# A change to a kernel

A Trainium2 kernel in Tile. Each change is traced through the code before it is run; then its result is given, and at the end why.

## The inputs

From the reference program:

~~~python
D_MODEL = 1024
BATCH = 1
SEQ = 512
DEPTH = 2
CHUNK = 64
Q_BLOCK = 128
N_A = DEPTH // 2
N_B = DEPTH - N_A
ALPHA = (2.0 * DEPTH) ** 0.25
BETA = (8.0 * DEPTH) ** -0.25
A_HEAD_DIM = 64
A_HEADS = D_MODEL // A_HEAD_DIM
LORA_W = 64
LORA_A = 64
LORA_G = 128
GN_EPS = 64e-5
B_HEAD_DIM = 64
B_HEADS = D_MODEL // (2 * B_HEAD_DIM)
SUBLN_EPS = 1e-5
REL_BUCKETS = 32
REL_MAX_DIST = 128
D_FF = 4 * D_MODEL
LN_EPS = 1e-5
kernel_name = "rwkv7_diffattn_yoco_deepnorm"
_drawn_inputs = setup_inputs
def setup_inputs(seed: int = 0) -> dict:
    key = jax.random.key(seed)
    ks = iter(jax.random.split(key, 40))
    d = D_MODEL
    f32 = jnp.float32
    def nrm(shape, s):
        return jax.random.normal(next(ks), shape, f32) * s
    x = jax.random.normal(next(ks), (BATCH, SEQ, d), f32)
    a_mu = jax.random.uniform(next(ks), (N_A, 6, d), f32)
    a_w_r = nrm((N_A, d, d), d ** -0.5)
    a_w_k = nrm((N_A, d, d), d ** -0.5)
    a_w_v = nrm((N_A, d, d), BETA * d ** -0.5)
    a_w_o = nrm((N_A, d, d), BETA * d ** -0.5)
    a_w0 = jax.random.uniform(next(ks), (N_A, d), f32, -6.0, 1.0)
    a_w1 = nrm((N_A, d, LORA_W), d ** -0.5)
    a_w2 = nrm((N_A, LORA_W, d), 0.5 * LORA_W ** -0.5)
    a_a0 = nrm((N_A, d), 0.1)
    a_a1 = nrm((N_A, d, LORA_A), d ** -0.5)
    a_a2 = nrm((N_A, LORA_A, d), 0.5 * LORA_A ** -0.5)
    a_g1 = nrm((N_A, d, LORA_G), d ** -0.5)
    a_g2 = nrm((N_A, LORA_G, d), LORA_G ** -0.5)
    a_k_k = 0.85 + nrm((N_A, d), 0.05)
    a_k_a = 1.0 + nrm((N_A, d), 0.05)
    a_r_k = nrm((N_A, A_HEADS, A_HEAD_DIM), 0.1)
    a_lnx_g = 1.0 + nrm((N_A, d), 0.05)
    a_lnx_b = nrm((N_A, d), 0.01)
    b_w_kv = jnp.concatenate([nrm((d, d), d ** -0.5), nrm((d, d), BETA * d ** -0.5)], axis=1)
    b_w_q = nrm((N_B, d, d), d ** -0.5)
    b_lam = nrm((N_B, 4, B_HEAD_DIM), 0.1)
    b_subln_g = 1.0 + nrm((N_B, 2 * B_HEAD_DIM), 0.05)
    b_w_o = nrm((N_B, d, d), BETA * d ** -0.5)
    rel_bias = nrm((REL_BUCKETS, B_HEADS), 0.5)
    mlp_w1 = nrm((DEPTH, d, D_FF), BETA * d ** -0.5)
    mlp_w2 = nrm((DEPTH, D_FF, d), BETA * D_FF ** -0.5)
    ln_g = 1.0 + nrm((DEPTH, 2, d), 0.05)
    ln_b = nrm((DEPTH, 2, d), 0.01)
    return {"x": x, "a_mu": a_mu, "a_w_r": a_w_r, "a_w_k": a_w_k, "a_w_v": a_w_v,
            "a_w_o": a_w_o, "a_w0": a_w0, "a_w1": a_w1, "a_w2": a_w2, "a_a0": a_a0,
            "a_a1": a_a1, "a_a2": a_a2, "a_g1": a_g1, "a_g2": a_g2, "a_k_k": a_k_k,
            "a_k_a": a_k_a, "a_r_k": a_r_k, "a_lnx_g": a_lnx_g, "a_lnx_b": a_lnx_b,
            "b_w_kv": b_w_kv, "b_w_q": b_w_q, "b_lam": b_lam, "b_subln_g": b_subln_g,
            "b_w_o": b_w_o, "rel_bias": rel_bias, "mlp_w1": mlp_w1, "mlp_w2": mlp_w2,
            "ln_g": ln_g, "ln_b": ln_b}
def setup_inputs(seed=0):
    import zlib
    import numpy as np
    out = dict(_drawn_inputs(seed))
    spreads = {}
    factors = {'a_w1': 8.0,
     'a_w2': 8.0,
     'a_a0': 6.934,
     'a_k_k': 20.461,
     'a_k_a': 5.46,
     'a_lnx_g': 5.964,
     'a_lnx_b': 34.443,
     'b_lam': 8.0,
     'b_subln_g': 4.683}
    for name, (base, spread) in spreads.items():
        noise = np.random.default_rng([zlib.crc32(name.encode()), seed]).standard_normal(out[name].shape)
        drawn = base * np.exp(spread * noise) if base else spread * noise
        out[name] = __import__('jax').numpy.asarray(drawn.astype(out[name].dtype))
    for name, factor in factors.items():
        out[name] = (out[name] * factor).astype(out[name].dtype)
    return out
~~~

## The kernel

This version passes the check below. Parts that the changes do not touch are left out, as marked.

~~~python
import math
from contextlib import ExitStack
import concourse.bass as bass
import concourse.tile as tile
from concourse import mybir
from concourse._compat import with_exitstack
F32 = mybir.dt.float32
F32R = mybir.dt.float32r
I32 = mybir.dt.int32
AF = mybir.ActivationFunctionType
ALU = mybir.AluOpType
AX = mybir.AxisListType
PSUM = bass.MemoryType.PSUM
DRAM = bass.MemoryType.DRAM
P = 128
D = 1024
T = 512
NT = T // P
NK = D // P
CH = 64
NCH = T // CH
HD = 64
NPAIR = 8
WCOL = 256
# ... lines 25 to 30 left out
SCALE = HD ** -0.5
# ... lines 32 to 35 left out
C_B2 = 384
C_SM = 386
C_J = 898
NCST = 898 + 128
V_MU, V_W0, V_A0, V_KK, V_KA, V_RK, V_LG, V_LB = 0, 6, 7, 8, 9, 10, 11, 12
NVEC = 13
class Trunk:
    def __init__(self, ctx, tc, a):
        self.ctx, self.tc, self.nc, self.a = ctx, tc, tc.nc, a
        self.n = 0
    def pool(self, name, bufs=1, side=None, space=None, ctx=None):
        kw = {}
        if side is not None:
            kw["side"] = side
        if space is not None:
            kw["space"] = space
        if space is None:
            kw["reuse_waits"] = "tile"
        return (ctx or self.ctx).enter_context(self.tc.tile_pool(name=name, bufs=bufs, **kw))
    def t(self, pool, tag, shape, dt=F32, bufs=None):
        self.n += 1
        kw = {} if bufs is None else {"bufs": bufs}
        return pool.tile(list(shape), dt, tag=tag, name=f"{tag}_{self.n}", **kw)
    def mul(self, eng, out, in0, in1):
        return eng.tensor_tensor(out=out, in0=in0, in1=in1, op=ALU.mult)
    def rsqrt(self, pool, tag, v, shape, bufs=4):
        nc = self.nc
        y = self.t(pool, tag, shape, bufs=bufs)
        w = self.t(pool, tag, shape, bufs=bufs)
        nc.vector.tensor_scalar(out=y.bitcast(I32), in0=v.bitcast(I32), scalar1=-0.5,
                                scalar2=1597463007.0, op0=ALU.mult, op1=ALU.add)
        for _ in range(3):
            nc.vector.tensor_tensor(out=w, in0=y, in1=y, op=ALU.mult)
            nc.vector.scalar_tensor_tensor(out=w, in0=w, scalar=-0.5, in1=v, op0=ALU.mult, op1=ALU.mult)
            nc.vector.scalar_tensor_tensor(out=y, in0=w, scalar=1.5, in1=y, op0=ALU.add, op1=ALU.mult)
        return y
    def split(self, hi, lo, src, lo_eng=None):
        self.nc.scalar.copy(out=hi, in_=src)
        (lo_eng or self.nc.vector).tensor_tensor(out=lo, in0=src, in1=hi, op=ALU.subtract)
    def weight(self, src, lo_eng=None):
        hi = self.t(self.wp, "whi", [P, NK, WCOL], F32R)
        lo = self.t(self.wp, "wlo", [P, NK, WCOL], F32R)
        h = NK // 2
        for i in range(2):
            s = self.t(self.ws, "wst", [P, h, WCOL])
            self.nc.sync.dma_start(out=s.rearrange("p k c -> p (k c)"), in_=src[:, i * h * WCOL:(i + 1) * h * WCOL])
            self.split(hi[:, i * h:(i + 1) * h], lo[:, i * h:(i + 1) * h], s, lo_eng)
        return hi, lo
    def mm3(self, ps, lhs, rhs, first, last):
        (lh, ll), (rh, rl) = lhs, rhs
        mm = self.nc.tensor.matmul
        mm(ps, lh, rh, start=first, stop=False)
        mm(ps, lh, rl, start=False, stop=False)
        mm(ps, ll, rh, start=False, stop=last)
    def dbg(self, name, ap):
        d = self.a.get("dbg", {})
        if name in d:
            self.nc.sync.dma_start(out=d[name], in_=ap)
    def setup(self):
        nc, a = self.nc, self.a
        cp = self.pool("const")
        self.cp = cp
        self.cst = self.t(cp, "cst", [P, NCST])
        self.cv = self.t(cp, "cv", [P, NVEC, NK])
        nc.sync.dma_start(out=self.cv, in_=a["cvec"])
        nc.sync.dma_start(out=self.cst, in_=a["cst"])
        self.ident = self.cst[:, C_ID:C_ID + P]
        self.dr = self.pool("dr", space=DRAM)
    def wunit(self, src, kh, lo_eng=None):
# ... lines 105 to 113 stand in the diff
        V, S, G, PE = nc.vector, nc.scalar, nc.gpsimd, nc.tensor
        cst, cv = self.cst, self.cv
        self.kD = self.t(self.dr, "kD", [NPAIR, P, T])
# ... lines 117 to 122 stand in the diff
        self.psA = self.ctx.enter_context(tc.tile_pool(name="psA", bufs=2, space=PSUM))
        psA = self.psA
        with ExitStack() as ph:
            psE = self.pool("psE", 2, space=PSUM, ctx=ph)
            psB = self.pool("psB", 4, space=PSUM, ctx=ph)
            lp = self.pool("lora", 1, ctx=ph)
            ip = self.pool("inv", 1, ctx=ph)
# ... lines 130 to 138 stand in the diff
            cka = self.t(lp, "cka", [P, NK])
            V.tensor_scalar(out=cka, in0=cv[:, V_KA, :], scalar1=-1.0, scalar2=1.0, op0=ALU.mult, op1=ALU.add)
            nka = self.t(lp, "nka", [P, NK])
            V.tensor_scalar_mul(nka, cv[:, V_KA, :], -1.0)
# ... lines 143 to 156 stand in the diff
                nc.sync.dma_start(out=xt[:, 2 * c:2 * c + 2, 1:T + 1], in_=a["xT"][:, 2 * c:2 * c + 2, :])
                nc.sync.dma_start(out=l1[:, 2 * c:2 * c + 2, :], in_=a["l1"][:, 2 * c:2 * c + 2, :])
# ... lines 159 to 183 stand in the diff
                    self.split(his[c], los[c], tmp)
                return his, los
            def proj_T(m, src):
                ps = [self.t(psA, "a", [P, T]) for _ in range(2)]
                for kh in range(2):
                    w = self.wunit(src, kh, G)
                    for h in range(2):
                        for k in range(4):
                            kk = 4 * kh + k
                            self.mm3(ps[h], tuple(z[:, k, h * P:(h + 1) * P] for z in w), (m[0][kk], m[1][kk]),
                                     kk == 0, kk == NK - 1)
                return ps
            mk = mix(2)
            pss = self.t(psB, "ch", [P, T])
# ... lines 198 to 218 stand in the diff
                ps = [self.t(psA, "a", [P, 2, WCOL]) for _ in range(2)]
                for kh in range(2):
                    w = self.wunit(a["wv"][g], kh, G)
                    for tt in range(NT):
                        for k in range(4):
                            kk = 4 * kh + k
# ... lines 225 to 239 stand in the diff
                g, q = p // 2, p % 2
                if q == 0:
                    start(g)
                gd = grp[g]
                gd[q] = el[p]
                self.amat(psE, q, gd)
                for half in range(2):
                    r0 = 64 * q + 32 * half
# ... lines 248 to 265 stand in the diff
            amat(1)
# ... lines 267 to 300 stand in the diff
        self.acc = [self.t(rp, f"acc{i}", [P, D]) for i in range(NT)]
        self.xh = [self.t(rp, f"xh{i}", [P, 4, T], F32R) for i in range(2)]
        self.xl = [self.t(rp, f"xl{i}", [P, 4, T], F32R) for i in range(2)]
        for i in range(NT):
            nc.sync.dma_start(out=self.acc[i], in_=a["x"][i * P:(i + 1) * P, :])
        with ExitStack() as ph:
            yp = self.pool("yT", 1, ctx=ph)
            yhi, ylo = [], []
            for p in range(NPAIR):
                yt = self.t(yp, "yt", [P, NT, P], bufs=3)
                nc.sync.dma_start(out=yt.rearrange("p a b -> p (a b)"), in_=self.yD[p])
                hi = self.t(yp, "yh", [P, NT, P], F32R, bufs=NPAIR)
                lo = self.t(yp, "yl", [P, NT, P], F32R, bufs=NPAIR)
                self.split(hi, lo, yt)
                yhi.append(hi)
                ylo.append(lo)
            self.outproj(a["wo"], yhi, ylo)
        self.ln(0)
    def amat(self, psA, q, gd):
        nc, cst = self.nc, self.cst
        PE = nc.tensor
        d = gd[q]
        ru, rv = slice(64 * q, 64 * q + 64), slice(64 - 64 * q, 128 - 64 * q)
        ra = gd["ra"][q]
        nat = gd["nat"][:, q]
        mask = cst[:, C_MASK:C_MASK + P].unsqueeze(1).to_broadcast([P, 4, P])
        for h in range(2):
            hs = slice(64 * h, 64 * h + 64)
            nc.sync.dma_start(out=ra[ru, h], in_=d["ar"][hs].rearrange("p c a t -> p c (a t)"))
            nc.sync.dma_start(out=gd["pc"][ru, h], in_=d["pc"][hs])
            for b in range(2):
                ps = self.t(psA, "e", [P, 4, P])
                cs = slice(4 * b, 4 * b + 4)
                for c in range(4):
                    PE.matmul(ps[:, c, :], d["bk"][hs, 4 * b + c].rearrange("p a t -> p (a t)"),
                              d["ar"][hs, 4 * b + c].rearrange("p a t -> p (a t)"), start=True, stop=True)
                nc.vector.tensor_tensor(out=gd["ab"][ru, h, cs, :], in0=ps[ru], in1=mask[ru], op=ALU.mult)
                nc.scalar.copy(out=ra[rv, h, cs, :], in_=ps[rv])
                self.mul(nc.gpsimd, ra[rv, h, cs, :], ra[rv, h, cs, :], mask[rv])
        for b in range(2):
            ps = self.t(psA, "e", [P, 4, P])
# ... lines 342 to 363 stand in the diff
        for s in range(31):
            n, m = 31 - s, s // 2 + 1
            tm = self.t(ip, "gtm", [P, 144], bufs=2)
            tmv = tm[:, 0:m * n].rearrange("p (i t) -> p i t", t=n)
            gv = GU[:, 0:m, s + 1:32]
            V.tensor_tensor(out=tmv, in0=GU[:, 0:m, s:s + 1].to_broadcast([P, m, n]),
                            in1=NU[:, s:s + 1, s + 1:32].to_broadcast([P, m, n]), op=ALU.mult)
# ... lines 371 to 397 stand in the diff
        cs = sg
        V.tensor_tensor_scan(cs, cst[:, C_SM:C_SM + T], sg, 0.0, ALU.mult, ALU.add)
# ... lines 400 to 409 stand in the diff
        V.scalar_tensor_tensor(out=rnb, in0=k32, scalar=nkk[:, p:p + 1], in1=rnb, op0=ALU.mult, op1=ALU.mult)
        ar = self.t(ep, "ar", [P, NCH, 2, CH], bufs=1)
        self.mul(G, ar[:, :, 0, :], c3(rnb), E1[:, :, 0:CH])
        bk = self.t(ep, "bk", [P, NCH, 2, CH], bufs=1)
        self.mul(G, rnb, rnb, av)
        V.tensor_tensor(out=bk[:, :, q, :], in0=c3(rnb), in1=c3(Ei), op=ALU.mult)
        V.tensor_scalar(out=av, in0=av, scalar1=nka[:, p:p + 1], scalar2=cka[:, p:p + 1], op0=ALU.mult, op1=ALU.add)
        V.tensor_tensor(out=k32, in0=k32, in1=av, op=ALU.mult)
# ... lines 418 to 513 stand in the diff
            for tt in range(NT):
                ps = self.t(self.psA, "a", [P, T])
                for k in range(NK):
                    self.mm3(ps[:, 0:WCOL], (yhi[k][:, tt, :], ylo[k][:, tt, :]), (w[0][:, k, :], w[1][:, k, :]),
                             k == 0, k == NK - 1)
                o = self.acc[tt][:, g * WCOL:(g + 1) * WCOL]
                self.nc.vector.scalar_tensor_tensor(out=o, in0=o, scalar=ALPHA, in1=ps[:, 0:WCOL], op0=ALU.mult, op1=ALU.add)
    def ln(self, i, final=False):
        nc, a = self.nc, self.a
        V, S, G, PE = nc.vector, nc.scalar, nc.gpsimd, nc.tensor
        with self.tc.tile_pool(name=f"ln{i}", bufs=1, reuse_waits="tile") as lp:
            gb = self.t(lp, "gb", [P, 2, D])
            nc.sync.dma_start(out=gb[:, 0, :], in_=a["lng"][i:i + 1, :].to_broadcast([P, D]))
            nc.sync.dma_start(out=gb[:, 1, :], in_=a["lnb"][i:i + 1, :].to_broadcast([P, D]))
            for tt in range(NT):
                x = self.acc[tt]
                st = self.t(lp, "st", [P, 2, 6], bufs=2)
                for j in range(2):
                    V.bn_stats(out=st[:, j, :], in_=x[:, j * T:(j + 1) * T])
                mv = self.t(lp, "mv", [P, 2], bufs=2)
                V.bn_aggr(out=mv, in_=st)
                v = self.t(lp, "ve", [P, 1], bufs=2)
                V.tensor_scalar_add(v, mv[:, 1:2], LN_EPS)
                r = self.rsqrt(lp, "lr", v, [P, 1])
                V.tensor_scalar(out=x, in0=x, scalar1=mv[:, 0:1], scalar2=r, op0=ALU.subtract, op1=ALU.mult)
                V.tensor_tensor(out=x, in0=x, in1=gb[:, 0, :], op=ALU.mult)
                V.tensor_tensor(out=x, in0=x, in1=gb[:, 1, :], op=ALU.add)
                if final:
                    nc.sync.dma_start(out=a["out"][tt * P:(tt + 1) * P, :], in_=x)
                    continue
                for j in range(2):
                    ps = self.t(self.psA, "a", [P, 4, P])
                    for c in range(4):
                        PE.transpose(ps[:, c, :], x[:, (4 * j + c) * P:(4 * j + c + 1) * P], self.ident)
                    self.split(self.xh[j][:, :, tt * P:(tt + 1) * P], self.xl[j][:, :, tt * P:(tt + 1) * P], ps)
    def xk(self, k):
        return self.xh[k // 4][:, k % 4, :], self.xl[k // 4][:, k % 4, :]
    def proj_T(self, w, c0, ps):
        for k in range(NK):
            self.mm3(ps, (w[0][:, k, c0:c0 + P], w[1][:, k, c0:c0 + P]), self.xk(k), k == 0, k == NK - 1)
    def mlp(self, l):
        nc, a = self.nc, self.a
        V, S, G = nc.vector, nc.scalar, nc.gpsimd
        with ExitStack() as ph:
            hp = self.pool("h", 1, ctx=ph)
            for grp in range(4):
                hs = []
                for j in range(4):
                    w = self.weight(a["m1"][l, 4 * grp + j])
                    for f in range(2):
                        ps = self.t(self.psA, "a", [P, T])
                        self.proj_T(w, f * P, ps)
                        r = self.t(hp, "r", [P, T], bufs=3)
                        S.activation(out=r, in_=ps, func=AF.Relu)
                        hh = self.t(hp, "hh", [P, T], F32R, bufs=16)
                        hl = self.t(hp, "hl", [P, T], F32R, bufs=16)
                        S.activation(out=hh, in_=r, func=AF.Square)
                        self.mul(G, r, r, r)
                        V.tensor_tensor(out=hl, in0=r, in1=hh, op=ALU.subtract)
                        hs.append((hh, hl))
                for n in range(4):
                    w = self.weight(a["m2"][l, grp, n])
                    for tt in range(NT):
                        ps = self.t(self.psA, "a", [P, T])
                        for k in range(NK):
                            self.mm3(ps[:, 0:WCOL], tuple(z[:, tt * P:(tt + 1) * P] for z in hs[k]),
                                     (w[0][:, k, :], w[1][:, k, :]), k == 0, k == NK - 1)
                        o = self.acc[tt][:, n * WCOL:(n + 1) * WCOL]
                        V.scalar_tensor_tensor(out=o, in0=o, scalar=ALPHA if grp == 0 else 1.0, in1=ps[:, 0:WCOL],
                                               op0=ALU.mult, op1=ALU.add)
    def attention(self):
        nc, a = self.nc, self.a
        V, S, G, PE = nc.vector, nc.scalar, nc.gpsimd, nc.tensor
        with ExitStack() as ph:
            ap = self.pool("att", 1, ctx=ph)
            psT = self.pool("psT", 2, space=PSUM, ctx=ph)
# ... lines 590 to 594 left out
            for c0, c1 in ((0, 512), (512, 640)):
                ps = self.t(self.psA, "a", [P, T])
                PE.matmul(ps[0:8, 0:c1 - c0], rb, oh[:, c0:c1], start=True, stop=True)
                V.tensor_copy(out=bv[:, c0:c1], in_=ps[0:8, 0:c1 - c0])
            bD = self.t(self.dr, "bD", [8, 640])
            nc.sync.dma_start(out=bD, in_=bv)
            lm = self.t(ap, "lm", [P, 4, HD])
            nc.sync.dma_start(out=lm.rearrange("p a d -> p (a d)"), in_=a["lam"].to_broadcast([P, 4 * HD]))
            lq = self.t(ap, "lq", [P, 2, HD])
            V.tensor_tensor(out=lq, in0=lm[:, 0::2, :], in1=lm[:, 1::2, :], op=ALU.mult)
            le = self.t(ap, "le", [P, 2])
            V.tensor_reduce(out=le, in_=lq, axis=AX.X, op=ALU.add)
            S.activation(out=le, in_=le, func=AF.Exp)
            nl = self.t(ap, "nl", [P, 1])
            V.scalar_tensor_tensor(out=nl, in0=le[:, 0:1], scalar=-1.0, in1=le[:, 1:2], op0=ALU.mult, op1=ALU.add)
# ... lines 610 to 617 left out
            for g in range(4):
# ... lines 619 to 638 left out
                for f in range(2):
# ... lines 640 to 642 left out
                    src = bD[h, 256:512]
# ... lines 644 to 650 left out
                    ss = self.t(ap, "ss", [P, NT], bufs=2)
                    for qb in range(NT):
# ... lines 653 to 673 left out
                        pt = self.t(psT, "t", [P, NT, P])
# ... lines 675 to 684 left out
                    rs = self.rsqrt(ap, "ar", ss, [P, NT])
                    orow = self.t(ap, "or", [P, NT, P], bufs=2)
                    pt = self.t(psT, "t", [P, NT, P])
# ... lines 688 to 691 left out
                    hi = self.t(ap, "yh", [P, NT, P], F32R, bufs=NPAIR)
                    lo = self.t(ap, "yl", [P, NT, P], F32R, bufs=NPAIR)
# ... lines 694 to 708 left out
def layout(inp):
    import numpy as np
    f = {k: np.asarray(v) for k, v in inp.items()}
    def cols(w):
# ... lines 713 to 724 left out
    l1 = np.concatenate([f["a_w1"][0], f["a_a1"][0], f["a_g1"][0]], axis=1)
# ... lines 726 to 740 left out
    cst = np.zeros((P, NCST), np.float32)
# ... lines 742 to 774 left out
~~~

## The check

Each version is built for the chip and then run in the instruction-level simulator with its race detector on. The run must end, and the outputs must be finite and agree with the reference within bounds. A version can fail by a data race, a semaphore race, a deadlock, NaN or inf, wrong values, a read of memory that it has not written, or a refusal by the build. The simulator fills memory that was never written with NaN and refuses most reads of bytes that still belong to an earlier tile. Tile gives a tile its slot at its first write; tiles of one tag take their slots in the order in which the code first writes them, while other ready work may be reordered; a deadlock over slots is found when the kernel is built. The race detector takes semaphore waits and drains, with what follows from them, as order. Queue order serves between TensorE's matmuls and transposes, except in the row-tile case below; on another engine it does not order a compute instruction's write after an earlier compute instruction's read, whatever the distance. It also counts as data races, when nothing orders them, two engines on one PSUM bank and 32-partition quadrant, reads included; two matmuls from different row tiles of one tiling mode into one bank and quadrant; and two Pool instructions in which different Q7 cores both read or both write the same 16 partitions, the cores being counted from each operand's start partition. A wait on an engine's compute instruction covers its earlier compute instructions. Most reads of SBUF or PSUM bytes last written under another tensor's name are refused, padding included.

## Change 1, to the kernel above

~~~diff
--- before.py
+++ after.py
@@ -105,9 +105,11 @@
         h = NK // 2
         hi = self.t(self.wp, "whi", [P, h, WCOL], F32R)
         lo = self.t(self.wp, "wlo", [P, h, WCOL], F32R)
-        s = self.t(self.ws, "wst", [P, h, WCOL])
-        self.nc.sync.dma_start(out=s.rearrange("p k c -> p (k c)"), in_=src[:, kh * h * WCOL:(kh + 1) * h * WCOL])
-        self.split(hi, lo, s, lo_eng)
+        for i in range(0, h, 2):
+            s = self.t(self.ws, "wst", [P, 2, WCOL])
+            k0 = kh * h + i
+            self.nc.sync.dma_start(out=s.rearrange("p k c -> p (k c)"), in_=src[:, k0 * WCOL:(k0 + 2) * WCOL])
+            self.split(hi[:, i:i + 2], lo[:, i:i + 2], s, lo_eng)
         return hi, lo
     def rwkv(self):
         nc, a, tc = self.nc, self.a, self.tc
@@ -117,6 +119,7 @@
         self.rD = self.t(self.dr, "rD", [NPAIR, P, T])
         self.vD = self.t(self.dr, "vD", [T, D])
         self.rnD = self.t(self.dr, "rnD", [16, T])
+        self.ssD = self.t(self.dr, "ssD", [16, T])
         nbD = self.t(self.dr, "nbD", [4, 2, 2, 16, 32, 32])
         gbD = self.t(self.dr, "gbD", [4, 2, 2, 16, 32, 32])
         self.yD = self.t(self.dr, "yD", [NPAIR, P, T])
@@ -130,9 +133,9 @@
             ep = self.pool("ew", 1, ctx=ph)
             ar_ = self.pool("arena", 12, ctx=ph)
             wx = ph.enter_context(ExitStack())
-            self.ws = self.pool("ws1", 2, side="right", ctx=wx)
-            self.wp = self.pool("wp1", 2, side="right", ctx=wx)
-            xc = wx.enter_context(ExitStack())
+            self.ws = self.pool("ws1", 3, ctx=wx)
+            self.wp = self.pool("wp1", 2, ctx=wx)
+            xc = ph.enter_context(ExitStack())
             xp = self.pool("xp", 1, side="right", ctx=xc)
             cvh = self.t(lp, "cvh", [P, 2, NK])
             S.activation(out=cvh, in_=cv[:, V_W0:V_A0 + 1, :], func=AF.Copy, scale=0.5)
@@ -143,14 +146,15 @@
             nkk = self.t(lp, "nkk", [P, NK])
             V.tensor_scalar_mul(nkk, cv[:, V_KK, :], -1.0)
             self.hg = self.t(lp, "hg", [P, T])
-            self.hw = self.t(lp, "hw", [64, T])
-            self.ha = self.t(lp, "ha", [64, T])
+            self.hwa = self.t(lp, "hwa", [P, T])
             self.cc = (cvh, cka, nka, nkk)
             cvm = self.t(lp, "cvm", [P, 6, NK])
             V.tensor_scalar(out=cvm, in0=cv[:, V_MU:V_MU + 6, :], scalar1=-1.0, scalar2=1.0, op0=ALU.mult, op1=ALU.add)
             def big(shape, dt=F32):
                 return self.t(ar_, "big", shape, dt)
             l1 = big([P, NK, 256])
+            lts = [big([P, 4, T]) for _ in range(2)]
+            lts = [t[:, j] for t in lts for j in range(4)]
             xt = self.t(xp, "xt", [P, NK, T + 1])
             V.memset(xt[:, :, 0:1], 0.0)
             for c in range(4):
@@ -159,25 +163,27 @@
             pw = self.t(psB, "ch", [P, T])
             pa = self.t(psB, "ch", [P, T])
             pg = self.t(psB, "ch", [P, T])
+            n = 0
             for c in range(NK):
                 x0 = xt[:, c, 1:T + 1]
-                xx = self.t(xp, "tmp", [P, T], bufs=4)
+                xx = lts[c % 2]
                 G.tensor_tensor(out=xx, in0=xt[:, c, 0:T], in1=x0, op=ALU.subtract)
-                for i, ps, c0, m in ((1, pw, 0, 64), (4, pa, 64, 64), (5, pg, 128, 128)):
-                    mx = self.t(xp, "tmp", [P, T], bufs=4)
+                for i, ps, c0, r in ((1, pw, 0, slice(0, 64)), (4, pa, 64, slice(64, P)), (5, pg, 128, slice(0, P))):
+                    mx = lts[2 + n % 6]
+                    n += 1
                     V.scalar_tensor_tensor(out=mx, in0=xx, scalar=cv[:, V_MU + i, c:c + 1], in1=x0,
                                            op0=ALU.mult, op1=ALU.add)
-                    PE.matmul(ps[0:m, :], l1[:, c, c0:c0 + m], mx, start=(c == 0), stop=(c == NK - 1))
+                    PE.matmul(ps[r, :], l1[:, c, c0:c0 + r.stop - r.start], mx, start=(c == 0), stop=(c == NK - 1))
+            S.activation(out=self.hwa[0:64], in_=pw[0:64, :], func=AF.Tanh)
             S.activation(out=self.hg, in_=pg, func=AF.Sigmoid)
-            S.activation(out=self.hw, in_=pw[0:64, :], func=AF.Tanh)
-            S.copy(out=self.ha, in_=pa[0:64, :])
+            S.copy(out=self.hwa[64:P], in_=pa[64:P, :])
             def mix(i):
                 his = [big([P, 4, T], F32R) for _ in range(2)]
                 los = [big([P, 4, T], F32R) for _ in range(2)]
                 his = [his[c // 4][:, c % 4, :] for c in range(NK)]
                 los = [los[c // 4][:, c % 4, :] for c in range(NK)]
                 for c in range(NK):
-                    tmp = self.t(xp, "tmp", [P, T], bufs=4)
+                    tmp = self.t(xp, "tmp", [P, T], bufs=3)
                     S.activation(out=tmp, in_=xt[:, c, 1:T + 1], func=AF.Copy, scale=cvm[:, i, c:c + 1])
                     V.scalar_tensor_tensor(out=tmp, in0=xt[:, c, 0:T], scalar=cv[:, V_MU + i, c:c + 1], in1=tmp,
                                            op0=ALU.mult, op1=ALU.add)
@@ -198,21 +204,24 @@
             for g in range(4):
                 for h, ps in enumerate(proj_T(mk, a["wk"][g])):
                     p = 2 * g + h
-                    ev = self.t(ip, "ev", [P, T], bufs=2)
+                    ev = self.t(self.ws, "ev", [P, T], bufs=2)
                     V.tensor_copy(out=ev, in_=ps)
                     nc.sync.dma_start(out=self.kD[p], in_=ev)
-                    sq = self.t(xp, "tmp", [P, T], bufs=4)
+                    sq = self.t(ep, "rnb", [P, T])
                     S.activation(out=sq, in_=ps, func=AF.Square, scale=cv[:, V_KK, p:p + 1])
                     PE.matmul(pss[0:16, :], cst[:, C_SEL + 16 * p:C_SEL + 16 * p + 16], sq,
                               start=(p == 0), stop=(p == NPAIR - 1))
             mr = mix(0)
-            ss = self.t(ip, "nu", [16, T])
-            V.tensor_scalar_max(ss, pss[0:16, :], 1e-24)
-            rn = self.rsqrt(ip, "ev", ss, [16, T], 2)
-            nc.sync.dma_start(out=self.rnD, in_=rn)
+            ss = self.t(ep, "rnb", [P, T])
+            V.tensor_scalar_max(ss[0:16], pss[0:16, :], 1e-24)
+            s8 = self.t(lp, "s8", [P, CH])
+            nc.sync.dma_start(out=self.ssD, in_=ss[0:16])
+            nc.sync.dma_start(out=s8, in_=self.ssD.rearrange("h (c t) -> (h c) t", t=CH))
+            rn = self.rsqrt(lp, "rn", s8, [P, CH], 2)
+            nc.sync.dma_start(out=self.rnD.rearrange("h (c t) -> (h c) t", t=CH), in_=rn)
             def r_proj(g):
                 for h, ps in enumerate(proj_T(mr, a["wr"][g])):
-                    ev = self.t(ip, "ev", [P, T], bufs=2)
+                    ev = self.t(self.ws, "ev", [P, T], bufs=2)
                     S.copy(out=ev, in_=ps)
                     nc.sync.dma_start(out=self.rD[2 * g + h], in_=ev)
             def v_proj(g):
@@ -225,15 +234,15 @@
                             self.mm3(ps[tt // 2][:, tt % 2, :], (mv[0][kk][:, tt * P:(tt + 1) * P], mv[1][kk][:, tt * P:(tt + 1) * P]),
                                      (w[0][:, k, :], w[1][:, k, :]), kk == 0 and tt % 2 == 0, kk == NK - 1 and tt % 2 == 1)
                 for i in range(2):
-                    vr = self.t(ip, "ev", [P, 2, WCOL], bufs=2)
+                    vr = self.t(self.ws, "ev", [P, 2, WCOL], bufs=2)
                     S.copy(out=vr, in_=ps[i])
                     nc.sync.dma_start(out=self.vD[2 * i * P:(2 * i + 2) * P, g * WCOL:(g + 1) * WCOL].rearrange("(b p) c -> p b c", p=P),
                                       in_=vr)
             grp, el = {}, {}
             def start(g):
                 grp[g] = {"ab": big([P, 2, NCH, P]), "ra": [big([P, 2, NCH, P]) for _ in range(2)],
-                          "nat": big([P, 2, NCH, P]), "gt": self.t(lp, "gt", [P, 16, 32], bufs=3),
-                          "pc": self.t(lp, "gpc", [P, 2, NCH], bufs=3)}
+                          "nat": big([P, 2, NCH, P]), "pc": self.t(lp, "gpc", [P, 2, NCH], bufs=3),
+                          "bon": self.t(lp, "bon", [P, NCH, 2], bufs=4)}
             def elem(p):
                 el[p] = self.elementwise(ep, lp, p, psE)
             def amat(p):
@@ -248,18 +257,13 @@
                     nc.sync.dma_start(out=nbD[g, q, half].rearrange("u s t -> s u t"),
                                       in_=gd["ab"].rearrange("p h c t -> p (h c) t")[r0:r0 + 32, :, 32 * half:32 * half + 32])
             def inv(g):
-                gd = grp[g]
-                self.inverse(ip, nbD[g], gbD[g])
-                for q in range(2):
-                    for half in range(2):
-                        r0 = 64 * q + 32 * half
-                        nc.sync.dma_start(out=gd["gt"][r0:r0 + 32], in_=gbD[g, q, half].rearrange("u s t -> s u t"))
+                self.inverse(ip, psE, nbD[g], gbD[g], grp[g])
             r_proj(0)
             elem(0)
             r_proj(1)
             mv = mix(3)
             xc.close()
-            cm = self.pool("cm", 1, side="right", ctx=wx)
+            cm = self.pool("cm", 1, side="right", ctx=ph)
             amat(0)
             elem(1)
             v_proj(0)
@@ -267,34 +271,30 @@
             inv(0)
             r_proj(2)
             r_proj(3)
-            def step(g, c):
-                gd = grp[g]
-                for q in range(2):
-                    if c == 0:
-                        gd[q]["yr"] = self.t(cm, "yr", [P, NT, P], bufs=4)
-                        gd[q]["sv"] = self.vload(cm, 0, 2 * g + q, True)
-                    self.chunk(psB, cm, c, g, q, gd)
             def early(p):
                 elem(p)
                 amat(p)
-            def fin(g):
-                for q in range(2):
-                    self.finish(cm, lp, psE, 2 * g + q, grp[g][q])
             early(2)
             early(3)
             v_proj(1)
             inv(1)
             v_proj(2)
             v_proj(3)
-            plan = {4: [lambda: early(4)],
-                    5: [lambda: early(5)], 6: [lambda: inv(2)], 8: [lambda: fin(0), lambda: early(6)],
-                    9: [lambda: early(7)], 10: [lambda: inv(3)], 12: [lambda: fin(1)], 16: [lambda: fin(2)], 20: [lambda: fin(3)]}
-            for st in range(21):
+            wx.close()
+            early(4)
+            early(5)
+            inv(2)
+            first = (0, 2, 4, 10)
+            plan = {8: [lambda: early(6), lambda: early(7), lambda: inv(3)]}
+            for st in range(first[3] + NCH + 1):
                 for f in plan.get(st, []):
                     f()
                 for g in range(4):
-                    if 0 <= st - 4 * g < NCH:
-                        step(g, st - 4 * g)
+                    c = st - first[g]
+                    if 0 <= c < NCH:
+                        self.chunk(psB, cm, c, g, grp[g])
+                    if c == NCH:
+                        self.finish(cm, lp, psE, g, grp[g])
         rp = self.pool("res", 1)
         self.ws = self.pool("ws", 4, side="right")
         self.wp = self.pool("wp", 2, side="right")
@@ -342,22 +342,24 @@
             for c in range(4):
                 PE.matmul(ps[:, c, :], d["bk"][:, 4 * b + c].rearrange("p a t -> p (a t)"), d["dg"][:, 4 * b + c], start=True, stop=True)
             nc.scalar.copy(out=nat[:, 4 * b:4 * b + 4], in_=ps)
-        d["ra"], d["nat"] = ra, nat
-    def vload(self, sp, c, p, zero=False):
-        rv = slice(64 - 64 * (p % 2), 128 - 64 * (p % 2))
-        ru = slice(64 * (p % 2), 64 * (p % 2) + 64)
-        t = self.t(sp, "uv", [P, 2, 2, HD], bufs=9)
-        src = self.vD[c * CH:(c + 1) * CH, p * P:(p + 1) * P]
-        for i in range(2):
-            self.nc.sync.dma_start(out=t[rv, i].rearrange("p h d -> p (h d)"), in_=src)
-        if zero:
-            self.nc.vector.memset(t[ru, 0], 0.0)
-        return t
-    def inverse(self, ip, nbD, gbD):
+        S = slice(64 * q, 64 * q + 64)
+        nc.scalar.copy(out=gd["bon"][S], in_=d["bon"][S])
+    def vload(self, cm, c, g):
+        r = []
+        for q in range(2):
+            rv = slice(64 - 64 * q, 128 - 64 * q)
+            t = self.t(cm, "uv", [P, 2, HD], bufs=12)
+            self.nc.sync.dma_start(out=t[rv].rearrange("p h d -> p (h d)"),
+                                   in_=self.vD[c * CH:(c + 1) * CH, (2 * g + q) * P:(2 * g + q + 1) * P])
+            if c == 0:
+                self.nc.vector.memset(t[64 * q:64 * q + 64], 0.0)
+            r.append(t)
+        return r
+    def inverse(self, ip, psE, nbD, gbD, gd):
         nc = self.nc
-        V = nc.vector
+        V, S, G, PE = nc.vector, nc.scalar, nc.gpsimd, nc.tensor
         NU = self.t(ip, "nu", [P, 32, 32])
-        GU = self.t(ip, "gu", [P, 16, 32])
+        GU = self.t(ip, "gu", [P, 16, 32], bufs=3)
         nc.sync.dma_start(out=GU, in_=self.a["i32"])
         for r in range(2):
             nc.sync.dma_start(out=NU[64 * r:64 * r + 64], in_=nbD.rearrange("p f u s t -> (p f u) s t"))
@@ -371,27 +373,54 @@
             V.tensor_tensor(out=gv, in0=gv, in1=tmv, op=ALU.add)
         for r in range(2):
             nc.sync.dma_start(out=gbD.rearrange("p f u (j r) t -> r (p f u) j t", r=2)[r], in_=GU[64 * r:64 * r + 64])
+        gt = self.t(ip, "gu", [P, 16, 32], bufs=3)
+        gf = self.t(ip, "gf", [P, 16, CH], bufs=3)
+        gd["gf"] = gf
+        half = [(slice(64 * q + 32 * f, 64 * q + 32 * f + 32), q, f) for q in range(2) for f in range(2)]
+        for R, q, f in half:
+            src = gbD[q, f].rearrange("u s t -> s u t")
+            nc.sync.dma_start(out=gt[R], in_=src)
+            nc.sync.dma_start(out=gf[R, :, 32 * f:32 * f + 32], in_=src)
+            if f == 1:
+                G.memset(gf[R, :, 0:32], 0.0)
+        gn = self.t(ip, "gu", [P, 16, 32], bufs=3)
+        V.transpose(out=gn.rearrange("p u t -> p (u t)"), in_=gt.rearrange("p u t -> p (u t)"))
+        ab = gd["ab"].rearrange("p h c t -> p (h c) t")
+        ps = self.t(psE, "e", [P, 16, 32])
+        for u in range(16):
+            for q in range(2):
+                R1, R2 = half[2 * q][0], half[2 * q + 1][0]
+                PE.matmul(ps[R2, u, :], ab[R1, u, 32:64], gn[R1, u, :], start=True, stop=True)
+        zs = self.t(ip, "gu", [P, 16, 32], bufs=3)
+        S.copy(out=zs[half[1][0]], in_=ps[half[1][0]])
+        V.tensor_copy(out=zs[half[3][0]], in_=ps[half[3][0]])
+        ps = self.t(psE, "e", [P, 16, 32])
+        for u in range(16):
+            for q in range(2):
+                R1, R2 = half[2 * q][0], half[2 * q + 1][0]
+                PE.matmul(ps[R1, u, :], zs[R2, u, :], gt[R2, u, :], start=True, stop=True)
+        S.copy(out=gf[half[0][0], :, 32:64], in_=ps[half[0][0]])
+        V.tensor_copy(out=gf[half[2][0], :, 32:64], in_=ps[half[2][0]])
     def elementwise(self, ep, lp, p, psA):
         nc, cst, cv = self.nc, self.cst, self.cv
         V, S, G, PE = nc.vector, nc.scalar, nc.gpsimd, nc.tensor
         cols = slice(p * P, (p + 1) * P)
         q = p % 2
         cvh, cka, nka, nkk = self.cc
-        w2 = self.t(lp, "w2", [64, P], bufs=2)
-        nc.sync.dma_start(out=w2, in_=self.a["w2"][:, cols])
-        a2 = self.t(lp, "a2", [64, P], bufs=2)
-        nc.sync.dma_start(out=a2, in_=self.a["a2"][:, cols])
+        wa = self.t(lp, "wa", [P, P], bufs=2)
+        nc.sync.dma_start(out=wa[0:64], in_=self.a["w2"][:, cols])
+        nc.sync.dma_start(out=wa[64:P], in_=self.a["a2"][:, cols])
         def c3(t):
             return t.rearrange("p (c t) -> p c t", t=CH)
         k32 = self.t(ep, "k32", [P, T], bufs=2)
         nc.sync.dma_start(out=k32, in_=self.kD[p])
         r32 = self.t(ep, "r32", [P, T], bufs=2)
         nc.sync.dma_start(out=r32, in_=self.rD[p])
-        rnb = self.t(ep, "rnb", [P, T], bufs=2)
+        rnb = self.t(ep, "rnb", [P, T])
         for h in range(2):
             nc.sync.dma_start(out=rnb[64 * h:64 * h + 64], in_=self.rnD[2 * p + h:2 * p + h + 1, :].to_broadcast([64, T]))
         ps = self.t(psA, "e", [P, T])
-        PE.matmul(ps, w2, self.hw, start=True, stop=True)
+        PE.matmul(ps, wa[0:64], self.hwa[0:64], start=True, stop=True)
         sg = self.t(ep, "t1", [P, T])
         S.activation(out=sg, in_=ps, func=AF.Tanh, bias=cvh[:, 0, p:p + 1], scale=0.5)
         V.tensor_scalar(out=sg, in0=sg, scalar1=0.5, scalar2=0.5, op0=ALU.mult, op1=ALU.add)
@@ -400,10 +429,10 @@
         E1 = self.t(ep, "e1", [P, NCH, CH + 1])
         V.memset(E1[:, :, 0:1], 1.0)
         S.activation(out=E1[:, :, 1:CH + 1], in_=c3(cs), func=AF.Exp, scale=-CDEC)
-        Ei = self.t(ep, "ei", [P, T])
+        Ei = cs
         S.activation(out=Ei, in_=cs, func=AF.Exp, scale=CDEC)
         ps = self.t(psA, "e", [P, T])
-        PE.matmul(ps, a2, self.ha, start=True, stop=True)
+        PE.matmul(ps, wa[64:P], self.hwa[64:P], start=True, stop=True)
         av = self.t(ep, "av", [P, T])
         S.activation(out=av, in_=ps, func=AF.Tanh, bias=cvh[:, 1, p:p + 1], scale=0.5)
         V.tensor_scalar(out=av, in0=av, scalar1=-0.5, scalar2=-0.5, op0=ALU.mult, op1=ALU.add)
@@ -418,96 +447,112 @@
         V.tensor_tensor(out=bk[:, :, 1 - q, :], in0=c3(k32), in1=c3(Ei), op=ALU.mult)
         V.tensor_tensor(out=ar[:, :, 1, :], in0=c3(r32), in1=E1[:, :, 1:CH + 1], op=ALU.mult)
         V.scalar_tensor_tensor(out=r32, in0=r32, scalar=cv[:, V_RK, p:p + 1], in1=k32, op0=ALU.mult, op1=ALU.mult)
-        pb = self.t(psA, "e", [P, NT, 2])
-        for tt in range(NT):
-            PE.matmul(pb[:, tt, :], r32[:, tt * P:(tt + 1) * P], cst[:, C_B2:C_B2 + 2], start=True, stop=True)
-        bon = self.t(ep, "bon", [P, NT, 2], bufs=4)
-        V.tensor_copy(out=bon, in_=pb)
+        R = slice(64 * q, 64 * q + 64)
+        pb = self.t(psA, "e", [P, NCH, 2])
+        for c in range(NCH):
+            PE.matmul(pb[R, c, :], r32[:, c * CH:(c + 1) * CH], cst[:, C_B2:C_B2 + 2], start=True, stop=True)
+        bon = self.t(ep, "bon", [P, NCH, 2], bufs=2)
+        V.tensor_copy(out=bon[R], in_=pb[R])
         pc = self.t(ep, "pc", [P, NCH], bufs=4)
         V.tensor_copy(out=pc.unsqueeze(2), in_=E1[:, :, CH:CH + 1])
         dg = self.t(ep, "dg", [P, NCH, P])
         self.mul(G, dg, pc.unsqueeze(2).to_broadcast([P, NCH, P]),
                  self.ident.unsqueeze(1).to_broadcast([P, NCH, P]))
         return {"ar": ar, "bk": bk, "dg": dg, "pc": pc, "bon": bon}
-    def chunk(self, psB, cm, c, g, q, gd):
+    def chunk(self, psB, cm, c, g, gd):
         nc = self.nc
-        V, S, PE = nc.vector, nc.scalar, nc.tensor
-        ab, gt, pc = gd["ab"], gd["gt"], gd["pc"]
-        d = gd[q]
+        V, S, G, PE = nc.vector, nc.scalar, nc.gpsimd, nc.tensor
+        ab, gf, pc, ra, nat = gd["ab"], gd["gf"], gd["pc"], gd["ra"], gd["nat"]
+        if c == 0:
+            gd["yr"] = self.t(cm, "yr", [P, NCH, 2, HD], bufs=2)
+            gd["sv"] = self.vload(cm, 0, g)
+        sv = gd["sv"]
         last = c == NCH - 1
+        R = [slice(0, 64), slice(64, P)]
+        QH = [(q, h) for q in range(2) for h in range(2)]
+        HQ = [(q, h) for h in range(2) for q in range(2)]
+        if not last:
+            nxt = self.vload(cm, c + 1, g)
+            if c:
+                sp_ = self.t(cm, "sps", [P, 2, HD], bufs=4)
+                for q in range(2):
+                    self.mul(G, sp_[R[q]], sv[q][R[q]], pc[R[q], :, c:c + 1].to_broadcast([64, 2, HD]))
         ch = self.t(psB, "ch", [P, 4, 2, HD])
-        rs = self.t(cm, "rs", [P, 2, HD], bufs=6)
-        R = slice(64 * q, 64 * q + 64)
-        R1, R2 = slice(64 * q, 64 * q + 32), slice(64 * q + 32, 64 * q + 64)
-        sv = d["sv"]
-        cp = S.copy
-        for h in range(2):
-            PE.matmul(ch[R, 0, h, :], d["ra"][:, h, c, 0:CH], sv[:, 0, h, :], start=True, stop=True)
-        cp(out=rs[R], in_=ch[R, 0])
-        for h in range(2):
-            PE.matmul(ch[R1, 1, h, :], gt[R1, 8 * h + c, :], rs[R1, h, :], start=True, stop=True)
-        cp(out=sv[R1, 1], in_=ch[R1, 1])
-        for h in range(2):
-            PE.matmul(ch[R2, 0, h, :], ab[R1, h, c, 32:64], sv[R1, 1, h, :], start=True, stop=True)
-        V.tensor_tensor(out=rs[R2], in0=ch[R2, 0], in1=rs[R2], op=ALU.add)
-        for h in range(2):
-            PE.matmul(ch[R2, 1, h, :], gt[R2, 8 * h + c, :], rs[R2, h, :], start=True, stop=True)
-        cp(out=sv[R2, 1], in_=ch[R2, 1])
-        nxt = None
+        rs = self.t(cm, "rs", [P, 2, HD], bufs=4)
+        for q, h in QH:
+            PE.matmul(ch[R[q], 0, h, :], ra[q][:, h, c, 0:CH], sv[q][:, h, :], start=True, stop=True)
+        S.copy(out=rs, in_=ch[:, 0])
+        for q, h in QH:
+            PE.matmul(ch[R[q], 3, h, :], ra[q][:, h, c, CH:2 * CH], sv[q][:, h, :], start=True, stop=True)
+        y = gd["yr"][:, c]
+        S.copy(out=y, in_=ch[:, 3])
+        for q, h in HQ:
+            PE.matmul(ch[R[q], 1, h, :], gf[R[q], 8 * h + c, :], rs[R[q], h, :], start=True, stop=True)
+        S.copy(out=sv[0][R[0]], in_=ch[R[0], 1])
+        V.tensor_copy(out=sv[1][R[1]], in_=ch[R[1], 1])
         if not last:
-            nxt = self.vload(cm, c + 1, 2 * g + q)
-            for h in range(2):
-                PE.matmul(ch[R, 2, h, :], d["nat"][:, c, 64 * h:64 * h + 64], sv[:, 1, h, :], start=True, stop=True)
-            if c:
-                for h in range(2):
-                    V.scalar_tensor_tensor(out=nxt[R, 0, h, :], in0=sv[R, 0, h, :], scalar=pc[R, h, c:c + 1], in1=ch[R, 2, h, :],
-                                           op0=ALU.mult, op1=ALU.add)
-            else:
-                V.tensor_copy(out=nxt[R, 0], in_=ch[R, 2])
-        y = slice(64 * (c % 2), 64 * (c % 2) + 64)
-        py = ch[:, 3]
-        for h in range(2):
-            PE.matmul(py[y, h, :], d["ra"][:, h, c, CH:2 * CH], sv[:, 0, h, :], start=True, stop=False)
-            PE.matmul(py[y, h, :], ab[R, h, c, CH:2 * CH], sv[R, 1, h, :], start=False, stop=True)
-        S.copy(out=d["yr"][y, c // 2, :], in_=py[y].rearrange("p h d -> p (h d)"))
-        d["sv"] = nxt
-    def finish(self, yp, lp, psE, p, d):
-        nc, a = self.nc, self.a
-        yr, bon = d["yr"], d["bon"]
+            for q, h in QH:
+                PE.matmul(ch[R[q], 2, h, :], nat[:, q, c, 64 * h:64 * h + 64], sv[q][:, h, :], start=True, stop=True)
+            for q in range(2):
+                if c:
+                    V.tensor_tensor(out=nxt[q][R[q]], in0=ch[R[q], 2], in1=sp_[R[q]], op=ALU.add)
+                else:
+                    V.tensor_copy(out=nxt[q][R[q]], in_=ch[R[q], 2])
+            gd["sv"] = nxt
+        for q, h in HQ:
+            PE.matmul(ch[R[q], 3, h, :], ab[R[q], h, c, CH:2 * CH], sv[q][R[q], h, :], start=True, stop=True)
+        V.tensor_tensor(out=y, in0=ch[:, 3], in1=y, op=ALU.add)
+    def finish(self, cm, lp, psE, g, gd):
+        nc, a, cv = self.nc, self.a, self.cv
+        yr = gd["yr"].rearrange("p c h d -> p c (h d)")
         V, S, G, PE = nc.vector, nc.scalar, nc.gpsimd, nc.tensor
-        cols = slice(p * P, (p + 1) * P)
-        g2 = self.t(lp, "g2", [P, P], bufs=2)
-        nc.sync.dma_start(out=g2, in_=a["g2"][:, cols])
-        y3 = yr.rearrange("p t (h d) -> p (t h) d", d=HD)
-        vr = self.t(yp, "vr", [P, NT, P], bufs=1)
-        nc.sync.dma_start(out=vr, in_=self.vD[:, cols].rearrange("(t p) d -> p t d", p=P))
-        v3 = vr.rearrange("p t (h d) -> p (t h) d", d=HD)
-        b3 = bon.rearrange("p t h -> p (t h)").unsqueeze(2).to_broadcast([P, 8, HD])
+        vr = self.t(cm, "vr", [P, NCH, P])
+        for q in range(2):
+            cols = slice((2 * g + q) * P, (2 * g + q + 1) * P)
+            nc.sync.dma_start(out=vr[64 * q:64 * q + 64], in_=self.vD[:, cols].rearrange("(c t) d -> t c d", t=CH))
+        y3 = yr.rearrange("p c (h d) -> p (c h) d", d=HD)
+        v3 = vr.rearrange("p c (h d) -> p (c h) d", d=HD)
+        b3 = gd["bon"].rearrange("p c h -> p (c h)").unsqueeze(2).to_broadcast([P, 16, HD])
         self.mul(G, v3, v3, b3)
-        m = self.t(yp, "gm", [P, 8], bufs=2)
+        m = self.t(cm, "gm", [P, 16])
         V.tensor_reduce(out=m, in_=y3, axis=AX.X, op=ALU.add)
         V.tensor_scalar_mul(m, m, 1.0 / HD)
-        V.tensor_tensor(out=y3, in0=y3, in1=m.unsqueeze(2).to_broadcast([P, 8, HD]), op=ALU.subtract)
-        sq = self.t(yp, "gsq", [P, 8, HD], bufs=1)
-        S.activation(out=sq, in_=y3, func=AF.Square)
-        s2 = self.t(yp, "gs2", [P, 8], bufs=2)
-        V.tensor_reduce(out=s2, in_=sq, axis=AX.X, op=ALU.add)
+        V.tensor_tensor(out=y3, in0=y3, in1=m.unsqueeze(2).to_broadcast([P, 16, HD]), op=ALU.subtract)
+        s2 = self.t(cm, "gs2", [P, 16])
+        for b in range(2):
+            sq = self.t(psE, "e", [P, 8, HD])
+            S.activation(out=sq, in_=y3[:, 8 * b:8 * b + 8], func=AF.Square)
+            V.tensor_reduce(out=s2[:, 8 * b:8 * b + 8], in_=sq, axis=AX.X, op=ALU.add)
         V.tensor_scalar(out=s2, in0=s2, scalar1=1.0 / HD, scalar2=GN_EPS, op0=ALU.mult, op1=ALU.add)
-        rs = self.rsqrt(yp, "gr", s2, [P, 8])
-        V.tensor_tensor(out=y3, in0=y3, in1=rs.unsqueeze(2).to_broadcast([P, 8, HD]), op=ALU.mult)
-        pt = self.t(psE, "e", [P, NT, P])
-        for tt in range(NT):
-            PE.transpose(pt[:, tt, :], yr[:, tt, :], self.ident)
-        yt = self.t(yp, "gsq", [P, NT, P], bufs=1)
-        S.activation(out=yt, in_=pt, func=AF.Identity, scale=self.cv[:, V_LG, p:p + 1], bias=self.cv[:, V_LB, p:p + 1])
-        pv = self.t(psE, "e", [P, NT, P])
-        for tt in range(NT):
-            PE.transpose(pv[:, tt, :], vr[:, tt, :], self.ident)
-        V.tensor_tensor(out=yt, in0=yt, in1=pv, op=ALU.add)
-        pg = self.t(psE, "e", [P, NT, P])
-        PE.matmul(pg.rearrange("p a b -> p (a b)"), g2, self.hg, start=True, stop=True)
-        V.tensor_tensor(out=yt, in0=yt, in1=pg, op=ALU.mult)
-        nc.sync.dma_start(out=self.yD[p], in_=yt.rearrange("p a b -> p (a b)"))
+        rs = self.rsqrt(cm, "gr", s2, [P, 16], 2)
+        V.tensor_tensor(out=y3, in0=y3, in1=rs.unsqueeze(2).to_broadcast([P, 16, HD]), op=ALU.mult)
+        yt = yr.rearrange("p (q b c) n -> p q b (c n)", q=2, b=2).rearrange("p q b (c t) -> p q b c t", t=CH)
+        pts = []
+        for b in range(2):
+            pt = self.t(psE, "e", [P, 4, P])
+            for c in range(4):
+                PE.transpose(pt[:, c, :], yr[:, 4 * b + c, :], self.ident)
+            pts.append(pt)
+        for b in range(2):
+            for q in range(2):
+                p = 2 * g + q
+                S.activation(out=yt[:, q, b], in_=pts[b][:, :, 64 * q:64 * q + 64], func=AF.Identity,
+                             scale=cv[:, V_LG, p:p + 1], bias=cv[:, V_LB, p:p + 1])
+        for b in range(2):
+            pv = self.t(psE, "e", [P, 4, P])
+            for c in range(4):
+                PE.transpose(pv[:, c, :], vr[:, 4 * b + c, :], self.ident)
+            for q in range(2):
+                V.tensor_tensor(out=yt[:, q, b], in0=yt[:, q, b], in1=pv[:, :, 64 * q:64 * q + 64], op=ALU.add)
+        for q in range(2):
+            p = 2 * g + q
+            g2 = self.t(lp, "g2", [P, P])
+            nc.sync.dma_start(out=g2, in_=a["g2"][:, p * P:(p + 1) * P])
+            pg = self.t(psE, "e", [P, T])
+            PE.matmul(pg, g2, self.hg, start=True, stop=True)
+            yq = yt[:, q].rearrange("p b c t -> p (b c t)")
+            V.tensor_tensor(out=yq, in0=yq, in1=pg, op=ALU.mult)
+            nc.sync.dma_start(out=self.yD[p], in_=yq)
     def outproj(self, w4, yhi, ylo):
         for g in range(4):
             w = self.weight(w4[g])
~~~

### Trace

1. Hunks in order.
- `wunit`: "wst" becomes [P,2,WCOL], with two DMAs and two splits per call.
- `ssD` is a new DRAM tile.
- ws1 (3 bufs) and wp1 move to the left side. xc is tied to `ph`.
- `hw`/`ha` become one `hwa`. `lts` are two "big" tiles sliced eight ways.
- First LoRA products: `pa` is now written at partitions 64:128. "tmp" drops to 3 bufs.
- "ev" moves to ws1. "rnb" also holds `sq` and `ss`. The rsqrt input is reshaped through `ssD`.
- `start`: "gt" goes, "bon" (4) arrives. `inv` hands psE to `inverse`.
- Main loop: `first = (0, 2, 4, 10)`, one `chunk` per group, finish at c == NCH.
- `amat`, `vload`, `inverse` build `bon`, "uv" (12) and "gf" (3). "gu" has 3 bufs.
- `elementwise`: `wa`, `Ei = cs`, bonus per chunk.
- `chunk`: tags "yr" (2), "sps" (4), "rs" (4), "ch".
- `finish`: "vr", "gm", "gs2", psE tiles, g2.

2. `wunit`: for kh=1, i=2, k0=6, so columns 1536:2048 feed hi[:, 2:4]. i=0 fills 0:2. The four k blocks are all covered.

3. LoRA: `pw`, `pa`, `pg` are separate banks. `pw` fills rows 0:64 and `pa` rows 64:128, each with K=128. `hwa` gets both halves, and `wa[64:P]` pairs with `hwa[64:P]` at the same start. `lts` gives xx two slices and mx six; n reaches 23 with slices 2..7. Reuse is an overlap inside one tile, which Tile orders.

4. Norm path: `ss[0:16]` goes to `ssD`, read back as (h c) t, 16*8=128 rows of 64, and returned to `rnD` in the same layout. The rsqrt runs over [P,CH], all written. Closed.

5. Left-side stack: ws1 and wp1 are opened last on the left, so `wx.close()` takes the top. cm sits on the right after xc closes. Space needs bytes.
- const: 4128+416=4544. lora: about 7200.
- inv: nu 4096, gu 6144, gf 12288, gtm 1152, in all 23680.
- ew: 28960. Arena: 12*8192=98304. ws1: 6144+4096=10240. wp1: 16384.
- Left plus const: 189312. With xp (16416+6144=22560): 211872.
- With cm instead: yr 8192, uv 6144, sps 2048, rs 2048, vr 4096, small 256, in all 22784, giving 212096.

The limit is about 208 KiB. Both fit as far as the printed tags show. PSUM: 2+2+4=8 banks.

6. Arena: l1, 2 lts, mk 4, mr 4 make 11. mv needs 15 in all, and l1, lts and mk are finished by then. start(0) leaves mr, mv, grp0 = 12. start(1) comes after r_proj(3) frees mr. start(2) follows v_proj(3), which frees mv. start(3) is at st 8, and group 0's last chunk is at st 7. gf, gpc (3 each) follow the same timing. The arena closes.

7. `inverse`: the first product gives ab12^T gt1^T, the second its transpose times gt2, so X = gt1·ab12·gt2 sits in gf[R1, :, 32:64]. The earlier two-stage solve applies gt2^T(ab12^T gt1^T r1 + r2), which is the transpose action of this block matrix. `G.memset` zeroes the lower left. zs is read only in its R2 rows, which are written. Row tiles 0 and 64 write quadrants 1 and 3, then row tiles 32 and 96 write quadrants 0 and 2, so no two row tiles share a quadrant. "gu" has four tiles over three slots: zs takes GU's slot after its DMAs, while gt and gn hold the others.

8. `chunk` values: sp_ reads sv[q][R[q]] before the u copy overwrites it. y's first part uses the state, the second uses u. nat sees u and v. All matmuls have start and stop True, so written bits lose no partial sum. At c=0, vload memsets the state rows. Values close. The Pool products read pc and sv at equal start partitions, both in SBUF. "uv" needs at most 8 live tiles against 12.

9. `finish` layout: pts holds both psE banks, both transposed before yr is overwritten. Flat position q*512+b*256+c*64+t matches token (4b+c)*64+t. ACT writes fp32 squares to PSUM, which is legal. Closed.

10. Does "yr" with two slots serve the new schedule? `gd["yr"] = self.t(cm, "yr", [P, NCH, 2, HD], bufs=2)` is taken once per group, first written by `S.copy(out=y, in_=ch[:, 3])` at c=0. Group 0 writes at st 0, group 1 at st 2, group 2 at st 4. The last access of group 0's yr is in `finish`, called when c == NCH, at st 8. Group 1's finish is at st 10. At st 4 both slots are therefore held, so group 2's first copy must wait until finish(0) is done.

11. Could the scheduler run ahead to finish(0)? It needs group 0's chunks 5, 6 and 7. Tag "ch" is first written in code order:
- st 4: g0c4, g1c2, g2c0
- st 5: g0c5, g1c3, g2c1
- st 6: g0c6, g1c4, g2c2

So g0c6's ch must follow g2c1's first write. That write is `PE.matmul(ch[R[q], 0, h, :], ra[q]..., sv[q]...)` and reads g2's next state. The state comes from ch slot 2 of g2c0, hence from u, hence from the gf matmul into slot 1. The gf matmul is emitted after `S.copy(out=y, in_=ch[:, 3])`, and `ch` is [P,4,2,HD], 2 KiB, one bank. A PE write and an ACT read of one bank are kept in order, since the Trainium skill's PSUM page requires guarding by bank and quadrant rather than address, and Tile serializes such pairs. So the gf matmul waits on the blocked copy.

12. The cycle: g2c0 copy of y → slot of yr → finish(0) → g0c7 → g0c6 → ch order behind g2c1 → g2 state → gf matmul of g2c0 → g2c0 copy of y. Spare ch slots do not help, because the order of first writes binds. "uv" binds as well: g0's later uv tiles can be written early by DMA, but that does not help ch. The old code had four yr tiles, two groups' worth, with fin(0) at st 8 before group 2's first step. The new start at st 4 puts three groups live over two slots.

13. Weighing: the space sums are narrow yet fit, and numerics, row tiles and Pool operands closed. The slot cycle on "yr" holds on every schedule and is met at build time, before any simulation. The remaining doubt is whether the bank dependency inside `ch` is really drawn; without it g2c1 could advance. The forecast is a deadlock.

Verdict before the run: it deadlocks (chance of passing: 8 in 100).

### Result

The version deadlocked.

~~~text
DeadlockException: Deadlock detected!
Tile g2_672_3764 (needed by I-3765, InstDMACopy from kernel.py::550) is waiting for a slot of tag 'g2' of pool 'lora' (bufs=1); all of that tag's slots are held by g2_670_3758.
Tile vr_691_3901 (needed by I-3902, InstDMACopy from kernel.py::512) is waiting for a slot of tag 'vr' of pool 'cm' (bufs=1); all of that tag's slots are held by vr_659_3701.
Tile yr_523_2955 (needed by I-2977, InstTensorCopy from kernel.py::488) is waiting for a slot of tag 'yr' of pool 'cm' (bufs=2); all of that tag's slots are held by yr_479_2659, yr_496_2771.
Tile uv_550_3139 (needed by I-3140, InstDMACopy from kernel.py::352) is waiting for a slot of tag 'uv' of pool 'cm' (bufs=12); all of that tag's slots are held by uv_524_2956, uv_525_2959, uv_526_2962, uv_527_2964, uv_530_2995, uv_531_2997, uv_535_3031, uv_536_3033, uv_540_3067, uv_541_3069, uv_545_3103, uv_546_3105.
Tile gf_654_3617 (needed by I-3622, InstMemset from kernel.py::385) is waiting for a slot of tag 'gf' of pool 'inv' (bufs=3); all of that tag's slots are held by gf_240_1259, gf_363_1930, gf_474_2575.
Tile gpc_591_3361 (needed by I-3364, InstDMACopy from kernel.py::330) is waiting for a slot of tag 'gpc' of pool 'lora' (bufs=3); all of that tag's slots are held by gpc_165_879, gpc_288_1550, gpc_411_2319.
Tile big_588_3358 (needed by I-3363, InstDMACopy from kernel.py::329) is waiting for a slot of tag 'big' of pool 'arena' (bufs=12); all of that tag's slots are held by big_161_875, big_162_876, big_163_877, big_164_878, big_284_1546, big_285_1547, big_286_1548, big_287_1549, big_407_2315, big_408_2316, big_409_2317, big_410_2318.
Tile e_595_3383 (needed by I-3384, InstMatmult from kernel.py::335) is waiting for a slot of tag 'e' of pool 'psE' (bufs=2); all of that tag's slots are held by e_593_3365, e_594_3373.
If the tiles on a line above must be live at the same time, raise bufs= for their tag or give some of them another tag.
  line 817, in kernel: nc, arrays = build(inputs)
[cut]
~~~

## Trying a fix

Steps 10 to 12 found it: yr_523_2955, group 2's tile, waits while groups 0 and 1 hold both "yr" slots. A third slot adds 4096 bytes to step 5's 212096, over about 208 KiB. Starting group 2 at st 8, after finish(0), keeps two live.

~~~diff
--- before.py
+++ after.py
@@ -285,5 +285,5 @@
             early(5)
             inv(2)
-            first = (0, 2, 4, 10)
+            first = (0, 2, 8, 10)
             plan = {8: [lambda: early(6), lambda: early(7), lambda: inv(3)]}
             for st in range(first[3] + NCH + 1):
~~~

At st 8 the group loop emits finish(0) before group 2's chunk 0, and at st 10 finish(1) before group 3's. Each "yr" slot is then freed by earlier code, so no "ch" order closes a cycle; "big", "gf" and "gpc" also wait only on chunks up to st 7. No space is added. The remaining risk is a race, wrong values or a tight memory total that the deadlock hid. Chance of passing: 80 in 100.

The patched version passed the check.

The run confirms that group 2's start at st 8 ends the deadlock and that the build, values and race checks then pass; the patched version was not run on a chip. It cures the fault, but gives up the overlap of groups 0 and 2, part of the change. The space sums rest on the trace's totals. Finish tiles in a pool opened after `wx.close()` could instead make room for three "yr" tiles.

## Why change 1 failed

The deciding rule comes from the check's text: a tile gets its slot at its first write, and tiles of one tag are first written in code order. When all slots are held, at least one holder's last use must therefore be reachable without the waiting write. Before the change, a group started four steps after the one before it, so each "yr" holder's `fin` stood in the code ahead of the write that needed its slot.

On a chip. The build stops while the instructions are being ordered, so no program exists and nothing reaches a chip.

The trace in hindsight. The forecast of a deadlock was right, and by the reported cause. Steps 10 to 12 decided it, and they hold.

Step 8 is false in "at most 8 live tiles against 12" for this version. From st 4 three groups run, each with two current and two next "uv" tiles, which makes 12. In the patched version two groups run at a time, and 8 is right.

Step 11 took the bank dependency as drawn, and step 13 left it in doubt. The message names the waiting copy but not that edge, so it supports the edge without proving it. The patched version built and passed, so the space doubt of step 5 and the numerics of steps 7 to 9 hid no second fault that the check finds.

To carry over. When a change staggers several groups through a shared loop, count the groups started before the first one finishes, and compare that with the slots of each tag held until the finish, following the first-write order of the other tags.
